# A change to a kernel

A Trainium2 kernel in Tile. Each change is traced through the code before it is run; then its result is given, and at the end why.

## The inputs

From the reference program:

~~~python
D_MODEL = 1024
BATCH = 1
SEQ = 2048
DEPTH = 1
GRID_W = 64
CTX_LEN = 256
N_HEADS_A = 8
HEAD_DIM_A = 128
WIDTH_A = N_HEADS_A * HEAD_DIM_A
QKV_CONV = 3
CHUNK = 64
WIDTH_B = 1024
N_GROUPS_B = 8
CONV_B = 3
N_DIR = 2
SPLIT_SIZES = (3 * WIDTH_A, WIDTH_A, 2 * N_DIR * N_HEADS_A, WIDTH_B, WIDTH_B, WIDTH_B, WIDTH_B, D_MODEL, D_MODEL)
IN_COLS = sum(SPLIT_SIZES)
DN_ALPHA = (2.0 * DEPTH) ** 0.25
DN_BETA = (8.0 * DEPTH) ** -0.25
LN_EPS = 1e-5
RMS_EPS = 1e-6
L2_EPS = 1e-6
kernel_name = "hybrid_gdn_shortconv_dit_block"
_first_inputs = setup_inputs
_drawn_inputs = setup_inputs
def setup_inputs(seed: int = 0) -> dict:
    key = jax.random.key(seed)
    ks = jax.random.split(key, 20)
    f32 = jnp.float32
    nrm = lambda k, shape, s: jax.random.normal(k, shape, f32) * s
    dt = jnp.exp(jax.random.uniform(ks[9], (DEPTH, N_DIR, N_HEADS_A), f32, np.log(1e-3), np.log(1e-1)))
    return {
        "x": nrm(ks[0], (BATCH, SEQ, D_MODEL), 1.0),
        "c": nrm(ks[1], (BATCH, D_MODEL), 1.0),
        "ctx": nrm(ks[2], (BATCH, CTX_LEN, D_MODEL), 1.0),
        "c_ctx": nrm(ks[3], (D_MODEL,), 1.0),
        "w_mod": nrm(ks[4], (DEPTH, D_MODEL, 3 * D_MODEL), 0.5 * D_MODEL ** -0.5),
        "b_mod": nrm(ks[5], (DEPTH, 3 * D_MODEL), 0.01),
        "w_in": nrm(ks[6], (DEPTH, D_MODEL, IN_COLS), D_MODEL ** -0.5),
        "b_in": nrm(ks[7], (DEPTH, IN_COLS), 0.01),
        "conv_qkv_w": nrm(ks[8], (DEPTH, QKV_CONV, 3 * WIDTH_A), QKV_CONV ** -0.5),
        "a_log": jnp.log(jax.random.uniform(ks[10], (DEPTH, N_DIR, N_HEADS_A), f32, 1.0, 16.0)),
        "dt_bias": dt + jnp.log(-jnp.expm1(-dt)),
        "o_norm_w": 1.0 + nrm(ks[11], (DEPTH, HEAD_DIM_A), 0.01),
        "conv_b_w": nrm(ks[12], (DEPTH, CONV_B, WIDTH_B), CONV_B ** -0.5),
        "conv_b_b": nrm(ks[13], (DEPTH, WIDTH_B), 0.01),
        "w_a": nrm(ks[14], (DEPTH, WIDTH_A, D_MODEL), DN_BETA * WIDTH_A ** -0.5),
        "w_b": nrm(ks[15], (DEPTH, WIDTH_B, D_MODEL), DN_BETA * WIDTH_B ** -0.5),
        "w_out": nrm(ks[16], (DEPTH, D_MODEL, D_MODEL), DN_BETA * D_MODEL ** -0.5),
        "ln_g": 1.0 + nrm(ks[17], (DEPTH, D_MODEL), 0.01),
        "ln_b": nrm(ks[18], (DEPTH, D_MODEL), 0.01),
    }
def setup_inputs(seed=0):
    import zlib
    import numpy as np
    out = dict(_first_inputs(seed))
    spreads = {}
    factors = {'ctx': 8.0,
     'c_ctx': 8.0,
     'b_mod': 8.0,
     'b_in': 8.0,
     'a_log': 8.0,
     'dt_bias': 5.424,
     'o_norm_w': 8.0,
     'conv_b_b': 8.0,
     'ln_g': 5.75,
     'ln_b': 5.802}
    for name, (base, spread) in spreads.items():
        noise = np.random.default_rng([zlib.crc32(name.encode()), seed]).standard_normal(out[name].shape)
        drawn = base * np.exp(spread * noise) if base else spread * noise
        out[name] = __import__('jax').numpy.asarray(drawn.astype(out[name].dtype))
    for name, factor in factors.items():
        out[name] = (out[name] * factor).astype(out[name].dtype)
    return out
def setup_inputs(seed=0):
    import zlib
    import numpy as np
    out = dict(_drawn_inputs(seed))
    spreads = {}
    factors = {'o_norm_w': 200.0,
     'conv_b_b': 200.0,
     'ln_g': 170.495,
     'ln_b': 180.538,
     'conv_b_w': 14.899,
     'w_b': 3.656}
    for name, (base, spread) in spreads.items():
        noise = np.random.default_rng([zlib.crc32(name.encode()), seed]).standard_normal(out[name].shape)
        drawn = base * np.exp(spread * noise) if base else spread * noise
        out[name] = __import__('jax').numpy.asarray(drawn.astype(out[name].dtype))
    for name, factor in factors.items():
        out[name] = (out[name] * factor).astype(out[name].dtype)
    return out
~~~

## The kernel

This version passes the check below. Parts that the changes do not touch are left out, as marked.

~~~python
from contextlib import ExitStack, contextmanager
import concourse.bass as bass
import concourse.tile as tile
from concourse import mybir
from concourse.masks import make_identity
F32 = mybir.dt.float32
FR = mybir.dt.float32r
AF = mybir.ActivationFunctionType
ALU = mybir.AluOpType
PSUM = bass.MemoryType.PSUM
DRAM = bass.MemoryType.DRAM
AXX = mybir.AxisListType.X
P = 128
D = 1024
KT = 8
H = 8
NX = 16
NCH = 18
L2_EPS = 1e-6
RMS_EPS = 1e-6
LN_EPS = 1e-5
DN_ALPHA = 2.0 ** 0.25
NEG = -1.0e30
FILL = lambda i: {-3: 24, -2: 84, -1: 56}[i] if i < 0 else 24 if i < 16 else 24 if i < 25 else 27
JOBS = [("b", t) for t in (1, 2, 0, 3)] + [("a", g) for g in range(4)]
ORDER, LATE = "1675243", "43"
GROUPS = [[6, 7, 8, 9], [4, 5, 10, 11], [2, 3, 12, 13], [0, 1, 14, 15]]
def bc(ap, n):
    return ap.to_broadcast([ap.shape[0], ap.shape[1], n])
class Kern:
    def __init__(self, tc):
        self.tc = tc
# ... lines 33 to 38 stand in the diff
        make_identity(nc, ident)
        self.ident = ident
        def blk(name, pat, sl, n, scale=None, **kw):
            t = pool.tile([P, n], F32, name=name)
            nc.vector.reduce_sum(t, sl(ident.rearrange(pat, **kw)), axis=mybir.AxisListType.XY if n == 1 else AXX)
            return t
        one = lambda name, b, lo, hi: blk(name, "p (a b) -> p a b", lambda v: v[:, :, lo:hi], 1, b=b)
        self.m16 = [one("m16l", 32, 0, 16), one("m16h", 32, 16, 32)]
        self.m32 = [one("m32l", 64, 0, 32), one("m32h", 64, 32, 64)]
        self.m64 = [one("m64l", 128, 0, 64), one("m64h", 128, 64, 128)]
        i16 = pool.tile([P, 16], F32, name="i16")
        nc.vector.reduce_sum(i16, ident.rearrange("p (a b) -> p b a", b=16), axis=AXX)
        self.i16 = i16
        io = tmp.tile([P, 16], F32, name="io16")
        nc.gpsimd.iota(io, pattern=[[1, 16]], base=0, channel_multiplier=0, allow_small_or_imprecise_dtypes=True)
        idx = tmp.tile([P, 1], F32, name="idx16")
        pr = tmp.tile([P, 16], F32, name="pr16")
        nc.vector.tensor_tensor(out=pr, in0=i16, in1=io, op=ALU.mult)
        nc.vector.reduce_sum(idx, pr, axis=AXX)
        self.tri16 = []
        for d, op in ((0, ALU.is_gt), (1, ALU.is_lt)):
            t = pool.tile([P, 16], F32, name=f"tri{d}")
            nc.vector.tensor_scalar(out=t, in0=io, scalar1=idx, scalar2=None, op0=op)
            self.tri16.append(t)
        self.mask = []
        for d in range(2):
            cm, st = (-1, 1) if d == 0 else (1, -1)
            mk = pool.tile([P, P], F32, name=f"mask{d}")
            nc.gpsimd.memset(mk, 0.0)
            nc.gpsimd.affine_select(out=mk, in_=mk, compare_op=ALU.is_ge, fill=NEG, base=0,
                                    pattern=[[st, P]], channel_multiplier=cm)
            self.mask.append(mk)
    def gdn_pools(self, es):
        tc = self.tc
        self.gb = self.pool(es, "gb", 2)
        self.g2 = es.enter_context(tc.tile_pool(name="g2", bufs=2, reuse_waits="tile"))
        self.g1 = es.enter_context(tc.tile_pool(name="g1", bufs=1, reuse_waits="tile"))
        self.pg = es.enter_context(tc.tile_pool(name="pg", bufs=2, space=PSUM, reuse_waits="tile"))
        self.pi = es.enter_context(tc.tile_pool(name="pi", bufs=2, space=PSUM, reuse_waits="tile"))
        self.pst = es.enter_context(tc.tile_pool(name="pst", bufs=2, space=PSUM, reuse_waits="tile"))
        self.S = [self.g1.tile([P, H, P], F32, name=f"S{d}") for d in range(2)]
# ... lines 80 to 86 stand in the diff
    def visit_load_q(self, v):
        if v["latent"]:
            v["qT"] = self.g1.tile([P, H, P], F32, name="qT")
            self.nc.sync.dma_start(v["qT"], v["src"]["qT"])
    def visit_load2(self, v):
        nc, g2, d, ci = self.nc, self.g2, v["d"], v["n"]
        src = v["src"]
        v["kt"] = kt = g2.tile([P, H, P], F32, name="kt")
        nc.sync.dma_start(kt, src["k"])
        v["vh"] = g2.tile([P, H, P], F32, name="vh")
        nc.sync.dma_start(v["vh"], src["v"])
        nc.gpsimd.tensor_tensor(out=kt, in0=kt, in1=bc(v["kd8"].unsqueeze(2), P), op=ALU.mult)
    def visit_decay(self, v):
        nc, g2, d, ci = self.nc, self.g2, v["d"], v["n"]
        gcT = self.gc[:, ci, d * 8:d * 8 + 8]
        cj = self.cc[:, ci, d * 8:d * 8 + 8]
        gcb = v["gcb"]
        gl = gcb[:, :, 127 if d == 0 else 0]
        t8 = g2.tile([P, 8], F32, name="t8", bufs=4)
        nc.vector.scalar_tensor_tensor(out=t8, in0=gcT, scalar=-1.0, in1=gl, op0=ALU.mult, op1=ALU.add)
        nc.vector.tensor_scalar(out=t8, in0=t8, scalar1=0.0, scalar2=None, op0=ALU.min)
        yield
        v["kd8"] = kd8 = g2.tile([P, 8], F32, name="kd8", bufs=4)
        nc.scalar.activation(out=kd8, in_=t8, func=AF.Exp)
        v["d8"] = d8 = g2.tile([P, 8], F32, name="d8", bufs=4)
        nc.scalar.activation(out=d8, in_=gl, func=AF.Exp)
        if v["latent"]:
            v["qd"] = qd = g2.tile([P, H, P], F32, name="qd", bufs=3)
            nc.scalar.activation(out=qd, in_=gcb, func=AF.Exp)
        yield
        nc.vector.tensor_tensor(out=kd8, in0=kd8, in1=cj, op=ALU.mult)
# ... lines 118 to 123 stand in the diff
        yield
        nc.vector.tensor_tensor(out=gcb, in0=gcb, in1=bc(cj.unsqueeze(2), P), op=ALU.mult)
    def gram_load(self, v, name):
        v[name] = self.g2.tile([P, H, P], F32, name=name, bufs=3)
        if v["again"]:
            self.nc.sync.dma_start(v[name], v["keep"][name])
    def gram(self, v, name, rhs):
        nc = self.nc
        N, kT, keep = v[name], v["kT"], v["keep"][name]
        if v["again"]:
            nc.vector.tensor_tensor(out=N, in0=N, in1=v["gcb"], op=ALU.mult)
            return
        for g in range(2):
            hs = slice(4 * g, 4 * g + 4)
            kk = self.pg.tile([P, 4, P], F32, name="gram")
            for h in range(4 * g, 4 * g + 4):
                nc.tensor.matmul(kk[:, h - 4 * g, :], kT[:, h, :], rhs[:, h, :], start=True, stop=True)
            if v["latent"]:
                kc = self.g1.tile([P, 4, P], F32, name="zat", bufs=2)
                nc.scalar.copy(out=kc, in_=kk)
                nc.scalar.dma_start(keep[:, hs], kc)
            nc.vector.tensor_tensor(out=N[:, hs], in0=kk, in1=v["gcb"][:, hs], op=ALU.mult)
    def inv_base(self, v):
        nc, g2, d, N = self.nc, self.g2, v["d"], v["N"]
        v["n32"] = n32 = g2.tile([P, H, 32], F32, name="n32")
        for g in range(4):
            s = slice(32 * g, 32 * g + 32)
            nc.scalar.mul(out=n32[s], in_=N[s, :, s], mul=-1.0)
        yield
        n16 = g2.tile([P, H, 16], F32, name="n16")
        rows = lambda t: t.unsqueeze(1).to_broadcast([P, H, 16])
        nc.scalar.mul(out=n16, in_=n32[:, :, 0:16], mul=self.m16[0])
        yield
        nc.vector.scalar_tensor_tensor(out=n16, in0=n32[:, :, 16:32], scalar=self.m16[1], in1=n16, op0=ALU.mult, op1=ALU.add)
        nc.vector.tensor_tensor(out=n16, in0=n16, in1=rows(self.tri16[d]), op=ALU.mult)
        R = g2.tile([P, H, 16], F32, name="R16")
        nc.gpsimd.tensor_copy(out=R, in_=rows(self.i16))
        order = list(range(0, 15) if d == 0 else range(15, 0, -1))
        left = lambda j: slice(j + 1, 16) if d == 0 else slice(0, j)
        def row(j):
            c = left(j)
            w = c.stop - c.start
            t = g2.tile([P, H * 15], F32, name="rb", bufs=3)[:, 0:H * w].rearrange("p (h c) -> p h c", c=w)
            nc.vector.stream_shuffle(t, n16[:, :, c], [j] * 16 + [16 + j] * 16)
            return t
        yield
        nxt = row(order[0])
        for i, j in enumerate(order):
            t, c = nxt, left(j)
            nc.vector.tensor_tensor(out=t, in0=t, in1=bc(R[:, :, j:j + 1], c.stop - c.start), op=ALU.mult)
            if i < 14:
                nxt = row(order[i + 1])
            nc.vector.tensor_tensor(out=R[:, :, c], in0=R[:, :, c], in1=t, op=ALU.add)
            yield
        v["r32"] = r32 = g2.tile([P, H, 32], F32, name="r32")
        for hf in range(2):
            nc.scalar.mul(out=r32[:, :, 16 * hf:16 * hf + 16], in_=R, mul=self.m16[hf])
        yield
        v["r32t"] = r32t = g2.tile([P, H, 32], F32, name="r32t")
        nc.vector.transpose(self.fl(r32t), self.fl(r32))
    @staticmethod
    def fl(t):
        return t.rearrange("p h c -> p (h c)")
    def inv_w16(self, v):
        nc = self.nc
        wp = self.pi.tile([P, H, 32], F32, name="pinv")
        for h in range(H):
            for g in range(4):
                s = slice(32 * g, 32 * g + 32)
                nc.tensor.matmul(wp[s, h, :], v["n32"][s, h, :], v["r32t"][s, h, :], start=True, stop=True)
        v["w16"] = self.g2.tile([P, H, 32], F32, name="w16", bufs=1)
        with self.tc.high_priority(100):
            nc.scalar.copy(out=v["w16"], in_=wp)
# ... lines 197 to 220 left out
    def inv_w32(self, v):
# ... lines 222 to 227 left out
        for _, p2 in self.blocks(v["d"], 32):
            with self.tc.high_priority(100):
                nc.scalar.copy(out=w32[p2], in_=wp[p2])
    def inv_d32(self, v):
# ... lines 232 to 242 left out
        for p1, _ in blks:
# ... lines 244 to 266 left out
    def st_ks(self, v):
# ... lines 268 to 271 left out
        for g in range(2):
            ps = self.pst.tile([P, 4, P], F32, name="pst")
            for h in range(4 * g, 4 * g + 4):
                nc.tensor.matmul(ps[:, h - 4 * g, :], v["kT"][:, h, :], S[:, h, :], start=True, stop=True)
# ... lines 276 to 278 left out
    def st_v(self, v, g):
# ... lines 280 to 283 left out
        v["v2", g] = v2 = self.g2.tile([P, 4, P], F32, name="v2")
        with self.tc.high_priority(100):
            nc.scalar.copy(out=v2, in_=ps)
    def st_o(self, v, g):
        nc, S, v2 = self.nc, self.S[v["d"]], v["v2", g]
        if v["latent"]:
            po = self.pst.tile([P, 4, P], F32, name="pst")
            for h in range(4 * g, 4 * g + 4):
                j = h - 4 * g
                nc.tensor.matmul(po[:, j, :], v["qd"][:, h, :], S[:, h, :], start=True, stop=False)
                nc.tensor.matmul(po[:, j, :], v["QK"][:, h, :], v2[:, j, :], start=False, stop=True)
            v["o_cb"][0](g, po)
    def st_u(self, v, g):
        nc, S, v2 = self.nc, self.S[v["d"]], v["v2", g]
        pu = self.pst.tile([P, 4, P], F32, name="pst")
        for h in range(4 * g, 4 * g + 4):
            nc.tensor.matmul(pu[:, h - 4 * g, :], v["kt"][:, h, :], v2[:, h - 4 * g, :], start=True, stop=True)
# ... lines 301 to 306 left out
    def load_w(self, w, m):
        parts = [self.wp.tile([P, KT, P], FR, name=n) for n in ("wh", "wl")]
        for t, src in zip(parts, self.w_d[w][m]):
            self.nc.sync.dma_start(t.bitcast(F32), src)
        return parts
# ... lines 312 to 321 left out
    def build(self, I, out):
        tc, nc, es = self.tc, self.nc, self.es
        self.I = I
        x2 = I["x"][0]
        self.w_in = I["w_in"][0]
        es.enter_context(tc.tile_pool(name="edge", bufs=1, side="right")).tile([P, 24], F32, name="edge")
# ... lines 328 to 338 left out
        self.w_d = {w: [[dt(f"{w}{p}d{m}", [P, KT, P]) for p in "hl"] for m in range(8)] for w in ("w_b", "w_a")}
        self.za_d = [dt(f"zad{i}", [4, P, H, P]) for i in range(4)]
        self.ga_d = [dt(f"gad{i}", [H, P, 512]) for i in range(4)]
        self.gb_d = [dt(f"gbd{i}", [H, P, 512]) for i in range(4)]
        self.mb_d = [dt(f"mbd{i}", [H, P, 512]) for i in range(4)]
        self.mg_d = [dt(f"mgd{i}", [H, P, 512]) for i in range(4)]
        self.ya_d = [dt(f"yad{i}", [H, P, 512]) for i in range(4)]
# ... lines 346 to 361 left out
        e1, eb, ef, e2, ew = (ExitStack() for _ in range(5))
# ... lines 363 to 377 left out
    def pool(self, es, name, bufs=1, **kw):
        return es.enter_context(self.tc.tile_pool(name=name, bufs=bufs, reuse_waits="tile", **kw))
    def projections(self, es, eb, cp):
        nc, I = self.nc, self.I
# ... lines 382 to 432 left out
        with self.tc.manual_schedule(engines={mybir.EngineType.PE}):
            for _ in steps:
# ... lines 435 to 438 left out
        at = None if t else [self.hb[1][2 * b:2 * b + 2] for b in range(4)]
        return [y for b in (0, 2) for y in self.tokens(self.st, [x[b], x[b + 1]], not t, at and at[b:b + 2])]
    def units(self, pair):
# ... lines 442 to 448 left out
        def phase(name, opening):
            def go():
                if "es" in ph:
                    ph["es"].close()
                ph["es"] = ExitStack()
                opening(ph["es"])
            return go
        def add(c0, evac, bias=None):
            out.append(dict(c0=c0, evac=evac, bias=bias))
# ... lines 458 to 473 left out
        def branch(m):
# ... lines 475 to 498 left out
            def evac_z(i, j, src):
# ... lines 500 to 504 left out
                for dst, part in zip(self.yb_d[tts(j)], (yh.bitcast(F32), zs)):
# ... lines 506 to 518 left out
        def open_g(e):
            ph["ev"] = self.pool(e, "eg", 2)
            if pair == 1:
                for i, part in enumerate(self.decays(self.pool(e, "gt"))):
                    part() if i == 0 else self.later(7 * i, part)
        first = len(out)
        for seg, dst in ((5, self.gb_d), (4, self.ga_d), (None, self.za_d)):
            for m in range(0, 8, 2):
                def evac(i, j, src, seg=seg, dst=dst, m=m):
                    b = (24 + m if seg is None else bcol(seg, m)) + i
                    zs = ph["ev"].tile([P, 512], F32, name="c11") if (i, j) == (0, 0) else src
                    if seg is None:
# ... lines 531 to 537 left out
                add(3072 + m * P if seg is None else cols(seg, m), evac)
# ... lines 539 to 557 left out
    def prep_b(self, k):
# ... lines 559 to 561 left out
        put = lambda c, src, eng=None: self.split(*self.B[c, k], src, eng)
        put("1", b11)
        put("3", b22, nc.vector)
        sub(b11, b12, b11)
        put("2", b21)
        sub(b12, b22, b12)
        put("5", b11, nc.vector)
        put("7", b12)
        sub(b12, b22, b11)
        put("6", b12, nc.vector)
        sub(b12, b12, b21)
        put("4", b12)
# ... lines 574 to 584 left out
    def renew(self):
        nc = self.nc
        tiles = {}
# ... lines 588 to 593 left out
        for i, c in enumerate(ORDER):
# ... lines 595 to 598 left out
            yield
    def parts_of_w(self):
# ... lines 601 to 603 left out
        def part(w, m):
# ... lines 605 to 608 left out
            for dst, src in zip(self.w_d[w][m], (hi, lo)):
                nc.sync.dma_start(dst, src.bitcast(F32))
        for i in range(16):
            self.later(4 + 14 * i, lambda i=i: part(("w_b", "w_a")[i // 8], i % 8))
    def gate_rows(self, pool):
# ... lines 614 to 616 left out
        for i in range(17):
# ... lines 618 to 634 left out
            yield
    def strassen(self, units):
# ... lines 637 to 639 left out
        def load(u):
            u["raw"] = []
            for kh in range(2):
                raw = ap.tile([P, 4, 256], F32, name=f"raw{kh}", bufs=2)
                nc.sync.dma_start(raw, self.w_in[512 * kh:512 * kh + 512, u["c0"]:u["c0"] + 256].rearrange("(k p) n -> p k n", p=P))
                u["raw"].append(raw)
# ... lines 646 to 666 left out
        def unit(u, nxt):
# ... lines 668 to 677 left out
            def combine(c, ps):
# ... lines 679 to 681 left out
                elif c == "6":
                    nc.vector.tensor_tensor(out=t["u2"], in0=ps, in1=t["u2"], op=ALU.add)
                elif c == "7":
                    t["u3"] = tile("u3")
                    nc.vector.tensor_tensor(out=t["u3"], in0=ps, in1=t["u2"], op=ALU.add)
                elif c == "5":
# ... lines 688 to 690 left out
                elif c == "2":
                    evac(0, 0, ps)
                elif c == "4":
# ... lines 694 to 698 left out
            for j, c in enumerate(ORDER):
# ... lines 700 to 711 left out
                if nxt or c not in "243":
                    post()
                else:
                    self.pending.append(post)
                if "renew" in u:
                    next(u["renew"])
                if nxt:
                    if j == 0:
                        sums(nxt)
                    split(nxt, c)
# ... lines 722 to 726 left out
        yield
        for n, cur in enumerate(units):
            nxt = units[n + 1] if n + 1 < len(units) else None
            if nxt:
                load(nxt)
            unit(cur, nxt)
# ... lines 733 to 736 left out
        self.pending.append(units[-1]["close"])
    def later(self, n, fn):
        self.due.append((self.tick + n, fn))
    def run_due(self):
# ... lines 741 to 743 left out
        for _, fn in now:
            fn()
    def modulation(self, cp, wmp):
        nc, I = self.nc, self.I
# ... lines 748 to 776 left out
        parts = (1, 3, 5)
# ... lines 778 to 784 left out
        pr = [pd.tile([4, 512], F32, name="pd") for _ in range(4)]
        mm = nc.tensor.matmul
        sl = [slice(m * 512, (m + 1) * 512) for m in range(4)]
        for k in range(KT):
            if k in parts:
                wh, wl = (wmp.tile([P, 2048], FR, name=n, bufs=2) for n in ("wmh", "wml"))
                for m in range(4):
                    self.split(wh[:, sl[m]], wl[:, sl[m]], wm[k][:, sl[m]], nc.vector if m % 2 else None)
            for m in range(4):
                if k in parts:
                    mm(pr[m], cr4[:, k, :], wh[:, sl[m]], start=False, stop=False)
                    mm(pr[m][0:2], cr4[:, k, 0:2], wl[:, sl[m]], start=False, stop=False)
                else:
                    mm(pr[m], cs4[:, k, :], wm[k][:, sl[m]], start=(k == 0), stop=(k == KT - 1))
# ... lines 799 to 809 left out
        for m in range(4):
            if m % 2:
                nc.vector.tensor_copy(out=mrow[:, sl[m]], in_=pr[m])
            else:
                nc.scalar.copy(out=mrow[:, sl[m]], in_=pr[m])
# ... lines 815 to 836 left out
    def tokens(self, pool, srcs, act=False, xs=None):
        nc, n = self.nc, len(srcs)
        xs = xs or [[pool.tile([P, D], F32, name="xt", bufs=None if pool is self.st else 2)] for _ in srcs]
# ... lines 840 to 949 left out
    def logits(self, pair):
# ... lines 951 to 956 left out
        for j, parts in enumerate(((("1", 0), ("2", 4)), (("1", 0), ("5", 0), ("3", 4)))):
            ps = self.pd.tile([P, 512], F32, name="pd")
            seq = [(a, b) for c, k0 in parts for k in range(4)
# ... lines 960 to 964 left out
    def decays(self, g1):
        abT = self.abT
        nc, I = self.nc, self.I
        tl = lambda n: g1.tile([P, NCH, 16], F32, name=n)
        tt = nc.vector.tensor_tensor
        ts = lambda o, i, a, op, b=None, op1=None: (nc.vector.tensor_scalar(out=o, in0=i, scalar1=a, scalar2=b, op0=op, op1=op1)
                                                    if op1 is not None else
                                                    nc.vector.tensor_scalar(out=o, in0=i, scalar1=a, scalar2=None, op0=op))
        stt = nc.vector.scalar_tensor_tensor
        rate = g1.tile([P, 16], F32, name="rate")
        dtb = g1.tile([P, 16], F32, name="dtb")
        rows = lambda t: t.unsqueeze(1).to_broadcast([P, NCH, 16])
        xg, y, z, p = tl("xg"), tl("gy"), tl("gz"), tl("gp")
        def logs():
# ... lines 979 to 981 left out
            tt(out=xg, in0=abT[:, :, 0:16], in1=rows(dtb), op=ALU.add)
            stt(out=y, in0=xg, scalar=-1.0, in1=xg, op0=ALU.mult, op1=ALU.max)
            nc.scalar.activation(out=y, in_=y, func=AF.Exp, scale=-1.0)
            ts(z, y, 2.0, ALU.add)
            nc.vector.reciprocal(z, z)
            tt(out=z, in0=z, in1=y, op=ALU.mult)
            tt(out=y, in0=z, in1=z, op=ALU.mult)
            ts(p, y, 1.0 / 17.0, ALU.mult)
            for k in (15, 13, 11, 9, 7, 5, 3):
                stt(out=p, in0=p, scalar=1.0 / k, in1=y, op0=ALU.add, op1=ALU.mult)
            stt(out=p, in0=p, scalar=1.0, in1=z, op0=ALU.add, op1=ALU.mult)
            ts(xg, xg, 0.0, ALU.max)
            stt(out=p, in0=p, scalar=2.0, in1=xg, op0=ALU.mult, op1=ALU.add)
            stt(out=p, in0=p, scalar=-1.0, in1=rows(rate), op0=ALU.mult, op1=ALU.mult)
            nc.scalar.activation(out=y, in_=abT[:, :, 16:32], func=AF.Exp, scale=-1.0)
            ts(y, y, 1.0, ALU.add)
            nc.vector.reciprocal(y, y)
            rk = g1.tile([P, NCH, 8], F32, name="rk")
            ts(rk, self.ssk, L2_EPS, ALU.add)
            nc.vector.reciprocal(rk, rk)
            for d in range(2):
                tt(out=self.cc[:, :, 8 * d:8 * d + 8], in0=y[:, :, 8 * d:8 * d + 8], in1=rk, op=ALU.mult)
        def sums():
            gv = p.rearrange("p c (d h) -> p d c h", d=2)
            cs = self.pt.tile([P, 2, NCH, 8], F32, name="pt")
            for d in range(2):
                tr = g1.tile([P, P], F32, name=f"tri{d}")
                nc.gpsimd.memset(tr, 1.0)
                nc.gpsimd.affine_select(out=tr, in_=tr, compare_op=ALU.is_ge, fill=0.0, base=0,
                                        pattern=[[1 - 2 * d, P]], channel_multiplier=2 * d - 1)
                nc.tensor.matmul(cs[:, d], tr, gv[:, d], start=True, stop=True)
            nc.vector.tensor_copy(out=self.gc.rearrange("p c (d h) -> p d c h", d=2), in_=cs)
            nc.scalar.activation(out=self.ngam, in_=self.gc, func=AF.Exp)
            ts(self.ngam, self.ngam, -1.0, ALU.mult)
        def turn():
            flat = self.gc.rearrange("p c h -> p (c h)")
            for i in range(3):
                tp = self.pt.tile([96, P], F32, name="pt")
                nc.tensor.transpose(tp, flat[:, 96 * i:96 * i + 96], self.ident)
                row = g1.tile([96, P], F32, name="gcrow", bufs=2)
                nc.vector.tensor_copy(out=row, in_=tp)
                nc.sync.dma_start(self.gc_d[6 * i:6 * i + 6, :].rearrange("c (h t) -> (c h) t", t=P), row)
        return [logs, sums, turn]
    def window(self, es, settle):
        tc, nc, I = self.tc, self.nc, self.I
        fa = es.enter_context(tc.tile_pool(name="fa", bufs=1, side="right", reuse_waits="tile"))
        fe = es.enter_context(tc.tile_pool(name="fe", bufs=2, side="right", reuse_waits="tile"))
        self.gk = self.pool(self.ek, "gk", side="right")
        cur = {k: (fa.tile([P, 512], FR, name=f"ah{k}"), fa.tile([P, 512], FR, name=f"al{k}")) for k in range(KT)}
        got = {}
        def fetch(job, k):
            if job[0] == "b":
                for t, src in zip(cur[k], self.yb_d[job[1]]):
                    nc.sync.dma_start(t.bitcast(F32), src[k])
            else:
                got[k] = fe.tile([P, 512], F32, name="yr", bufs=8)
                nc.sync.dma_start(got[k], self.ya_d[job[1]][k])
        def feed(job, k, eng=None):
            if job[0] == "b":
                fetch(job, k)
            else:
                self.split(*cur[k], got.pop(k), eng)
        def ahead(job, m):
            gt = fe.tile([P, 512], F32, name="gt")
            if job[0] == "b":
                nc.sync.dma_start(gt, self.gb_d[job[1]][m])
                return gt, None
            mt = fe.tile([P, 512], F32, name="mt")
            for i, c in enumerate(GROUPS[job[1]][::2]):
                sl = slice((c % 4) * P, (c % 4) * P + 256)
                nc.sync.dma_start(gt[:, 256 * i:256 * i + 256], self.ga_d[c // 4][m][:, sl])
                nc.sync.dma_start(mt[:, 256 * i:256 * i + 256], self.mb_d[c // 4][m][:, sl])
            return gt, mt
        def evac(job, m, ps, gt, mt):
# ... lines 1056 to 1062 stand in the diff
        self.job_at, self.tail = 0, False
        for k in range(KT):
            fetch(jobs[0], k)
        w0 = self.load_w("w_b", 0)
        while self.pending:
            self.pending.pop(0)()
        settle()
        pd = self.pf
        def fillers():
            mm = nc.tensor.matmul
            fed, w = True, [w0]
            for jn, job in enumerate(jobs):
                nxt = jobs[jn + 1] if jn + 1 < len(jobs) else None
                self.job_at = jn
                if self.tail:
                    yield
                while not ready(job):
                    yield True
                W = "w_b" if job[0] == "b" else "w_a"
                if not fed:
                    w = [self.load_w(W, 0)]
                    for k in range(KT):
                        fetch(job, k)
                    if not self.tail:
                        yield True
                    if job[0] == "a":
                        for k in range(KT):
                            feed(job, k, nc.vector if self.tail and k % 2 else None)
                fed = False
                for m in range(8):
                    ps = pd.tile([P, 512], F32, name="pf")
                    wh, wl = w.pop(0)
# ... lines 1095 to 1103 stand in the diff
                    for k in range(KT):
                        ah, al = cur[k]
                        mm(ps, wh[:, k, :], ah, start=(k == 0), stop=False)
                        yield
                        mm(ps, wh[:, k, :], al, start=False, stop=False)
                        yield
                        mm(ps, wl[:, k, :], ah, start=False, stop=(k == KT - 1))
                        if m == 7 and fed:
                            feed(nxt, k, nc.vector if self.tail and k % 2 else None)
                        if k < KT - 1:
                            yield
                    evac(job, m, ps, *end)
                    yield
        def src(d, n):
            tt, b = n // 4, n % 4
            s = dict(kT=self.kT_d[tt][b], k=self.k_d[tt][b], v=self.v_d[tt][b],
                     gc=self.gc_d[n, d * 1024:(d + 1) * 1024].partition_broadcast(P))
            if tt < 4:
                s["qT"] = self.qT_d[tt][b]
            return s
        order = [[16, 17] + list(range(16)), [17, 16] + list(range(15, -1, -1))]
        late = []
        def o_cb(n, again):
            op = {}
            def ahead():
                for g in range(2 if again else 0):
                    op[g] = self.g1.tile([P, 4, P], F32, name="op", bufs=2)
                    nc.sync.dma_start(op[g], self.o_d[n][:, 4 * g:4 * g + 4])
            def cb(g, po):
                hs = slice(4 * g, 4 * g + 4)
                ot = self.g1.tile([P, 4, P], F32, name="ot", bufs=4)
                if not again:
                    nc.scalar.copy(out=ot, in_=po)
                    nc.scalar.dma_start(self.o_d[n][:, hs], ot)
                else:
                    nc.vector.tensor_tensor(out=ot, in0=po, in1=op[g], op=ALU.add)
                    late.append((n, hs, ot))
            return cb, ahead
        vs, seen = [], set()
        for s in range(18):
            for d in range(2):
                n = order[d][s]
                vs.append(dict(d=d, n=n, latent=n < 16, first=s == 0, src=src(d, n), o_cb=o_cb(n, n < 16 and n in seen),
                               again=n < 16 and n in seen,
                               keep=dict(N=self.kk_d[n], QK=self.kq_d[n]) if n < 16 else dict(N=None, QK=None)))
                seen.add(n)
        nv = len(vs)
        fil = fillers()
        def dense(n):
            for _ in range(n):
                if next(fil, None):
                    return
        ET = mybir.EngineType
        with tc.manual_schedule(engines={ET.PE, ET.DVE, ET.Activation, ET.Pool, ET.SP}):
            norms, sol, turned = iter(()), iter(()), []
            def go(it, n=1):
                for _ in range(n):
                    next(it, None)
            def turn():
                for n, parts in turned:
# ... lines 1164 to 1172 stand in the diff
                if v0:
# ... lines 1174 to 1183 stand in the diff
                    self.visit_load2(v1)
                    self.inv_w16(v1)
                if v2 and v2["latent"]:
# ... lines 1187 to 1197 stand in the diff
                    self.st_v(v0, 1)
                go(sol)
                if v1:
                    self.inv_x16(v1)
                go(dec)
# ... lines 1203 to 1208 stand in the diff
                go(sol, 2)
                if v0:
                    self.st_u(v0, 0)
                if v1:
                    self.inv_w32(v1)
                go(dec)
# ... lines 1215 to 1220 stand in the diff
                    turned.append((n, parts))
                go(norms)
                go(sol, 2)
                if i >= -1:
# ... lines 1225 to 1235 stand in the diff
                    self.inv_w64(v1)
                go(norms)
                go(sol, 9)
                go(dec)
                if i < -1:
                    dense(FILL(i) - FILL(i) // 2)
                if v3:
                    self.gram(v3, "N", v3["kT"])
# ... lines 1244 to 1258 stand in the diff
        shp = list(x.shape)
        y = pool.tile(shp, F32, name="nry", bufs=2)
        t = pool.tile(shp, F32, name="nrt", bufs=1)
        I32 = mybir.dt.int32
        nc.vector.tensor_scalar(out=y.bitcast(I32), in0=x.bitcast(I32), scalar1=-0.5, scalar2=float(0x5F3759DF), op0=ALU.mult, op1=ALU.add)
        for _ in range(3):
            nc.vector.scalar_tensor_tensor(out=t, in0=y, scalar=-0.5, in1=y, op0=ALU.mult, op1=ALU.mult)
            nc.vector.tensor_tensor(out=t, in0=t, in1=x, op=ALU.mult)
            nc.vector.scalar_tensor_tensor(out=y, in0=t, scalar=1.5, in1=y, op0=ALU.add, op1=ALU.mult)
        return y
    def norm(self, n, parts):
# ... lines 1270 to 1275 stand in the diff
                nc.scalar.activation(out=jk, in_=o[:, j, :], func=AF.Square, accum_out=ms[:, hs.start + j:hs.start + j + 1])
            yield
        e8 = g2.tile([P, H], F32, name="e8")
        nc.vector.tensor_scalar(out=e8, in0=self.ssq[:, n, :], scalar1=L2_EPS, scalar2=RMS_EPS * P, op0=ALU.add, op1=ALU.mult)
        nc.vector.scalar_tensor_tensor(out=ms, in0=ms, scalar=1.0 / P, in1=e8, op0=ALU.mult, op1=ALU.add)
        ms = self.rsqrt(g2, ms)
        yield
        for hs, o in parts:
            for j in range(4):
                nc.scalar.mul(out=o[:, j, :], in_=o[:, j, :], mul=ms[:, hs.start + j:hs.start + j + 1])
            yield
    def norm_out(self, n, parts):
# ... lines 1288 to 1301 stand in the diff
        wo = I["w_out"][0]
        vec, gp, mm = nc.vector, nc.gpsimd, nc.tensor.matmul
        po = self.pool(es, "po", 6, space=PSUM)
        bo = self.pool(es, "bo")
        self.B = B = {}
        for c in ORDER:
            for k in range(4):
                B[c, k] = bo.tile([P, 512], FR, name=f"oh{c}{k}"), bo.tile([P, 512], FR, name=f"ol{c}{k}")
        bank = lambda: po.tile([P, 512], F32, name="po")
        def go(n):
            for _ in range(n):
                next(fil, None)
        eo = ExitStack()
        gate = self.pool(eo, "og").tile([P, D], F32, name="gate")
        st = self.pool(eo, "ow", 5)
        er = ExitStack()
        rp = self.pool(er, "or")
        rows = rp.tile([3, D], F32, name="rows")
        ones = rp.tile([3, P], F32, name="ones")
        nc.vector.memset(ones, 1.0)
        nc.sync.dma_start(rows[0:2], self.gate_d)
        nc.sync.dma_start(rows[2:3], I["b_mod"][:, 2048:3072])
        go(24)
        for hf in range(2):
            cs = slice(512 * hf, 512 * hf + 512)
            pg = bank()
            mm(pg, ones, rows[:, cs], start=True, stop=True)
            nc.scalar.mul(out=gate[:, cs], in_=pg, mul=0.5)
        er.close()
        def operands():
            b = {}
            def load(k, i):
                j, kk = ((0, k), (1, k), (1, k + 4), (0, k + 4))[i]
                b[k, i] = st.tile([P, 512], F32, name="ow")
                nc.scalar.dma_start(b[k, i], wo[kk * P:kk * P + P, 512 * j:512 * j + 512])
            sub = lambda o, x, y: vec.tensor_tensor(out=o, in0=x, in1=y, op=ALU.subtract)
            for i in range(4):
                load(0, i)
            yield
            for k in range(4):
                b11, b12, b22, b21 = b4 = [b.pop((k, i)) for i in range(4)]
                put = lambda c, src, eng=None: self.split(*B[c, k], src, eng)
                for i, t in enumerate(b4):
                    cs = slice(512, D) if i in (1, 2) else slice(0, 512)
                    (gp if i % 2 else vec).tensor_tensor(out=t, in0=t, in1=gate[:, cs], op=ALU.mult)
                    yield
                if k < 3:
                    for i in range(5 - 4):
                        load(k + 1, i)
                put("1", b11)
                yield
                put("3", b22, vec)
                yield
                sub(b11, b12, b11)
                put("2", b21)
                yield
                sub(b12, b22, b12)
                put("5", b11, vec)
                yield
                put("7", b12)
                yield
                sub(b12, b22, b11)
                put("6", b12, vec)
                yield
                sub(b12, b12, b21)
                put("4", b12)
                yield
                if k < 3:
                    for i in range(5 - 4, 4):
                        load(k + 1, i)
        for _ in operands():
            go(9)
        eo.close()
        units = [(gi, p) for gi in range(4) for p in range(2)]
        pools = [self.pool(es, "o0")]
        A, raw, src = {}, {}, {}
        def load(u):
            gi, p = units[u]
            raw[u] = [pools[u % 2].tile([P, 4, 256], F32, name=f"raw{kh}") for kh in range(2)]
            for kh in range(2):
                nc.sync.dma_start(raw[u][kh], self.mg_d[gi][4 * kh:4 * kh + 4, :, 256 * p:256 * p + 256].rearrange("k p n -> p k n"))
# ... lines 1383 to 1387 left out
        def sums(u, eng):
# ... lines 1389 to 1392 left out
            for e, o, a, b, op in ((eng, s1, a21, a22, ALU.add), (vec, s2, s1, a11, ALU.subtract),
                                   (eng, s3, a11, a21, ALU.subtract), (vec, s4, a12, s2, ALU.subtract)):
                if u or o is not s2:
# ... lines 1396 to 1403 left out
        for _ in fil:
            pass
        ew.close()
        pools.append(self.pool(es, "o1"))
# ... lines 1408 to 1416 left out
        for u, (gi, p) in enumerate(units):
            more = u + 1 < len(units)
            n = GROUPS[gi][2 * p] * P
# ... lines 1420 to 1430 left out
            def put(i, j):
                o = part(t, i, j)
                vec.bn_stats(ls[:, i, j], o)
                left[i] -= 1
                if left[i]:
                    return
                mv = op.tile([P, 2], F32, name="lnmv")
                vec.bn_aggr(mv, ls[:, i].rearrange("p a b -> p (a b)"))
                nc.scalar.activation(out=mv[:, 1:2], in_=mv[:, 1:2], func=AF.Sqrt, bias=self.eps_ln)
                vec.reciprocal(mv[:, 1:2], mv[:, 1:2])
                for j in range(2):
                    cs = slice(512 * j, 512 * j + 512)
                    o = part(t, i, j)
                    stt(out=o, in0=o, scalar=mv[:, 0:1], in1=lng[:, cs], op0=ALU.subtract, op1=ALU.mult)
                    stt(out=o, in0=o, scalar=mv[:, 1:2], in1=lnb[:, cs], op0=ALU.mult, op1=ALU.add)
                    nc.sync.dma_start(out2[n + i * P:n + i * P + P, cs], o)
            kept = {}
            for j, c in enumerate(ORDER):
# ... lines 1449 to 1459 left out
                elif c == "6":
                    tt(out=u2, in0=ps, in1=u2, op=ALU.add)
                elif c == "7":
                    tt(out=u3, in0=ps, in1=u2, op=ALU.add)
                elif c == "5":
                    tt(out=z, in0=ps, in1=u3, op=ALU.add)
                    add_x(1, 1, z)
                    put(1, 1)
                    add_x(0, 1, u2)
                    add_x(1, 0, u3)
                elif c == "2":
                    add_x(0, 0, ps)
                    put(0, 0)
                elif c == "4":
                    tt(out=u3, in0=u3, in1=ps, op=ALU.subtract)
                    put(1, 0)
                else:
                    tt(out=u2, in0=ps, in1=u2, op=ALU.add)
                    put(0, 1)
# ... lines 1479 to 1482 left out
_INS = ["x", "c", "ctx", "c_ctx", "w_mod", "b_mod", "w_in", "b_in", "conv_qkv_w", "a_log", "dt_bias", "o_norm_w",
        "conv_b_w", "conv_b_b", "w_a", "w_b", "w_out", "ln_g", "ln_b"]
# ... lines 1485 to 1500 left out
~~~

## The check

Each version is built for the chip and then run in the instruction-level simulator with its race detector on. The run must end, and the outputs must be finite and agree with the reference within bounds. A version can fail by a data race, a semaphore race, a deadlock, NaN or inf, wrong values, a read of memory that it has not written, or a refusal by the build. The simulator fills memory that was never written with NaN and refuses most reads of bytes that still belong to an earlier tile. Tile gives a tile its slot at its first write; tiles of one tag take their slots in the order in which the code first writes them, while other ready work may be reordered; a deadlock over slots is found when the kernel is built.

## Change 1, to the kernel above

~~~diff
--- before.py
+++ after.py
@@ -33,6 +33,7 @@
         self.nc = tc.nc
         self.es = ExitStack()
         self.due, self.tick, self.phase_of, self.pending, self.tail = [], 0, {}, [], False
+        self.hold = []
     def consts(self, pool, tmp):
         nc = self.nc
         ident = pool.tile([P, P], F32, name="ident")
@@ -80,7 +81,7 @@
     def visit_load(self, v):
         nc, g2 = self.nc, self.g2
         src = v["src"]
-        v["kT"] = self.gk.tile([P, H, P], F32, name="kT", bufs=3)
+        v["kT"] = self.gk.tile([P, H, P], F32, name="kT", bufs=4)
         nc.sync.dma_start(v["kT"], src["kT"])
         v["gcb"] = self.gb.tile([P, H, P], F32, name="gcb")
         nc.sync.dma_start(v["gcb"].rearrange("p h t -> p (h t)"), src["gc"])
@@ -118,6 +119,7 @@
         for h in range(H):
             nc.vector.scalar_tensor_tensor(out=gcb[:, h, :], in0=gcb[:, h, :], scalar=gcT[:, h:h + 1], in1=self.mask[d],
                                            op0=ALU.subtract, op1=ALU.min)
+        yield
         nc.scalar.activation(out=gcb, in_=gcb, func=AF.Exp)
         if v["latent"]:
             nc.gpsimd.tensor_tensor(out=qd, in0=qd, in1=v["qT"], op=ALU.mult)
@@ -1056,7 +1058,8 @@
             nc.vector.scalar_tensor_tensor(out=gt, in0=gt, scalar=1.0, in1=ps, op0=ALU.add, op1=ALU.mult)
             if job[0] == "a":
                 (nc.vector if self.tail else nc.gpsimd).tensor_tensor(out=gt, in0=gt, in1=mt, op=ALU.add)
-            nc.sync.dma_start((self.mb_d if job[0] == "b" else self.mg_d)[job[1]][m], gt)
+            put = lambda: nc.sync.dma_start((self.mb_d if job[0] == "b" else self.mg_d)[job[1]][m], gt)
+            put() if self.tail else self.hold.append(put)
         jobs = JOBS
         done = set()
         ready = lambda j: j[0] == "b" or done.issuperset(GROUPS[j[1]])
@@ -1095,9 +1098,10 @@
                     end = ahead(job, m)
                     if m < 7:
                         w.append(self.load_w(W, m + 1))
-                    elif nxt is not None and ready(nxt):
+                    elif fed:
+                        w.append(self.load_w("w_b" if nxt[0] == "b" else "w_a", 0))
+                    if m == 6 and nxt is not None and ready(nxt):
                         fed = True
-                        w.append(self.load_w("w_b" if nxt[0] == "b" else "w_a", 0))
                         if nxt[0] == "a":
                             for k in range(KT):
                                 fetch(nxt, k)
@@ -1164,9 +1168,16 @@
                     self.norm_out(n, parts)
                     done.add(n)
                 turned.clear()
+            shelf = []
+            def ship(all=False):
+                for fn in shelf + (self.hold if all else []):
+                    fn()
+                shelf[:] = [] if all else self.hold
+                self.hold.clear()
+            self.visit_load(vs[0])
             for i in range(-3, nv):
                 get = lambda k: vs[i + k] if 0 <= i + k < nv else None
-                v0, v1, v2, v3 = get(0), get(1), get(2), get(3)
+                v0, v1, v2, v3, v4 = (get(k) for k in range(5))
                 dec = self.visit_decay(v3) if v3 else iter(())
                 if i < -1:
                     dense(FILL(i) // 2)
@@ -1174,10 +1185,7 @@
                     self.st_ks(v0)
                     v0["o_cb"][1]()
                 if v3:
-                    self.visit_load(v3)
                     self.gram_load(v3, "N")
-                if v2 and v2["latent"]:
-                    self.gram_load(v2, "QK")
                 go(sol, 2)
                 go(norms)
                 if v1:
@@ -1187,11 +1195,14 @@
                     self.gram(v2, "QK", v2["qT"])
                 if i == -1 or v2 and v2["again"] or not v2:
                     dense(8)
-                if v3:
-                    self.visit_load_q(v3)
+                ship()
                 go(sol, 2)
                 if v1:
                     self.inv_d16(v1)
+                if v3:
+                    self.visit_load_q(v3)
+                if v4:
+                    self.visit_load(v4)
                 go(sol)
                 if v0:
                     self.st_v(v0, 0)
@@ -1203,6 +1214,7 @@
                 turn()
                 if i >= -1:
                     dense(4)
+                ship()
                 go(sol, 2)
                 if v0:
                     self.st_o(v0, 0)
@@ -1215,6 +1227,8 @@
                 go(sol, 2)
                 if v0:
                     self.st_o(v0, 1)
+                if v3 and v3["latent"]:
+                    self.gram_load(v3, "QK")
                 if late:
                     n, parts = late[0][0], [late.pop(0)[1:], late.pop(0)[1:]]
                     norms = self.norm(n, parts)
@@ -1225,11 +1239,13 @@
                     dense(4)
                 if v0:
                     self.st_u(v0, 1)
+                go(dec)
                 if v1:
                     self.inv_d32(v1)
+                ship()
+                go(norms)
+                go(sol, 2)
                 go(dec)
-                go(norms)
-                go(sol, 9)
                 if i >= -1:
                     dense(8)
                 if v1:
@@ -1244,15 +1260,18 @@
                     sol = self.inv_base(v3)
                 if i == -1 or v3 and v3["again"] or not v3:
                     dense(8)
+                ship()
                 if v1:
                     self.inv_d64(v1)
                 go(sol, 2)
                 go(norms)
                 if i == -1 or not v3 or not v3["again"]:
                     dense(8)
-                go(sol)
+            ship()
+            ship(True)
             go(norms, 9)
             turn()
+            ship(True)
             return fil
     def rsqrt(self, pool, x):
         nc = self.nc
@@ -1270,6 +1289,9 @@
         nc = self.nc
         g1, g2 = self.g1, self.g2
         ms = g2.tile([P, H], F32, name="ms")
+        self.za = [g1.tile([P, 4, P], F32, name="zat", bufs=2) for _ in parts]
+        for (hs, _), za in zip(parts, self.za):
+            nc.sync.dma_start(za, self.za_d[n // 4][n % 4][:, hs, :])
         for hs, o in parts:
             for j in range(4):
                 jk = g1.tile([P, P], mybir.dt.bfloat16, name="jk")
@@ -1288,14 +1310,12 @@
         nc, g1 = self.nc, self.g1
         gi, = [g for g in range(4) if n in GROUPS[g]]
         sl = slice(GROUPS[gi].index(n) * P, GROUPS[gi].index(n) * P + P)
-        for hs, o in parts:
-            za = g1.tile([P, 4, P], F32, name="zat", bufs=2)
-            nc.sync.dma_start(za, self.za_d[n // 4][n % 4][:, hs, :])
+        for (hs, o), za in zip(parts, self.za):
             tp = self.pg.tile([P, 4, P], F32, name="gram")
             for j in range(4):
                 nc.tensor.transpose(tp[:, j, :], o[:, j, :], self.ident)
             nc.vector.scalar_tensor_tensor(out=za, in0=tp, scalar=self.cvT[:, 104:105], in1=za, op0=ALU.mult, op1=ALU.mult)
-            nc.sync.dma_start(self.ya_d[gi][hs, :, sl].rearrange("h p t -> p h t"), za)
+            self.hold.append(lambda hs=hs, za=za: nc.sync.dma_start(self.ya_d[gi][hs, :, sl].rearrange("h p t -> p h t"), za))
     def final(self, es, ew, x2, out2, fil):
         nc, I = self.nc, self.I
         self.tail = True
~~~

### Trace

1. Hunks in order.
 - `self.hold = []`: a list of deferred stores.
 - `kT` in `gk`: `bufs=3` becomes 4, which adds 8·128·4 = 4096 bytes per partition.
 - `visit_decay`: one more `yield`, before the Exp of `gcb`.
 - `evac`: the `gt` store on SP is put in `hold` unless `tail`.
 - `fillers`: the next job's first weights and its `fed` flag are split. `fed` is set at m == 6 and the load comes at m == 7.
 - Schedule: `shelf`, `ship`, `visit_load(vs[0])` up front, `v4`.
 - The loads `kT`/`gcb`, `QK` and `qT` move, `go(dec)` is placed anew, and `ship()` calls are added.
 - `norm` allocates and loads two `zat` tiles. `norm_out` uses them and defers the `ya_d` stores.

2. `kT`. `visit_load(v4)` comes after `st_ks(v0)`, the last printed reader of v0's `kT`. Live are v1, v2, v3, v4, which is four tiles in four slots. The space growth is 4 KiB and the pool totals are left out, so no sum can be formed.

3. `gcb`, pool `gb`, two slots. At `visit_load(v4)` the printed `gram(v2, "QK", ...)` has already read v2's `gcb`. Live are v3 and v4. For i = -3, v3 = vs[0] was loaded up front and v4 = vs[1] is loaded in the loop. This closes.

4. `visit_decay` has yields after t8, after the Exps, after the mask loop (new) and after the Exp of `gcb`, which gives five segments. `go(dec)` stands after `inv_x16`, after `inv_w32`, after `st_u(v0, 1)`, after the third `ship` group and after `inv_w64`: five calls. The `qT` product is in segment four, and `visit_load_q(v3)` precedes segment one. `gram(v3, "N", ...)` follows segment five. This closes.

5. `QK`, three slots, now loaded for v3 after `st_o(v0, 1)`. v0's tile has had its last read, so v1, v2, v3 fit. Is the saved gram in DRAM before it is read back? The first repeated visit is vs[20] (d=0, s=10, n=8), and n=8 was first seen at vs[19] (d=1, s=9). vs[19] is v2 at i=17, where `gram(v2, "QK", ...)` stores `kq_d[8]`. vs[20] is v3 in that same iteration, and its load is traced later. The dependency is therefore write then read, and Tile orders it.

6. `ship()` without `all` runs the functions in `shelf`, then moves `hold` into `shelf`. A store deferred in `hold` is traced only at the second `ship()` after its `append`. The lambda in `evac` closes over that call's own `gt`, `job`, `m`, and the `norm_out` lambda binds `hs` and `za`, so late binding does no harm. The question is whether a tile tag is needed again before the second `ship()`.

7. `gt` is `fe.tile([P, 512], F32, name="gt")` in pool `fe`, `bufs=2`. One tile is taken per m in `ahead(job, m)`, by a DMA on SP. The steps per m: each k has two yields, plus a third for k < 7, which makes 23. The 24th `next` does the last matmul and `evac`, then yields. So `evac` of m = 0 happens at call 24 and `ahead` of m = 1 at call 25. `evac` of m = 1 is at call 48 and `ahead` of m = 2 at call 49. The first job is ("b", 1), ready, with `tail` False and `fed` True, so there is no early True yield.

8. Calls during i = -3:
 - `dense(FILL(i) // 2)` = 12, calls 1–12.
 - v2 = get(2) is index -1, hence None, so `dense(8)` gives calls 13–20; then `ship()`.
 - The `ship()` after `turn()` and the one after `inv_d32`, all with empty lists. The `dense` calls guarded by `i >= -1` do not run.
 - `dense(FILL(i) - FILL(i) // 2)` = 12, calls 21–32. `evac` 0 at call 24 puts put0 in `hold`; `ahead` 1 at call 25 writes gt1.
 - `ship()` after the N gram: `shelf` was empty, and put0 moves to `shelf` untraced.
 - `dense(8)`, calls 33–40.

9. Start of i = -2: `dense(84 // 2)` = 42, calls 41–82, with no `ship()` before or within it. Call 48 does `evac` 1 and put1 joins `hold`. Call 49 does `ahead` for m = 2 and `nc.sync.dma_start(gt, self.gb_d[...][m])` writes gt2. Two slots are held by gt0 and gt1. gt0's last accessor is put0, still in `shelf`, which is first traced at the next `ship()`, after call 82. Call 73 also writes gt3.

10. Does anything let put0 run ahead of the gt2 load? Both are SP DMAs, and the window is under `tc.manual_schedule(engines={ET.PE, ET.DVE, ET.Activation, ET.Pool, ET.SP})`, so SP keeps code order. gt2 gets its slot at its first write, and that waits until gt0 is released. gt0's release waits for put0. put0 stands behind gt2's load on SP. This is a cycle, and it does not depend on timing. In the old code the store was traced inside `evac`, before the next `ahead`, so no cycle arose.

11. `zat`, pool `g1`, two slots, shared with `kc` in `gram`. Latent first-visit grams end with vs[19] at i = 17, before the first `late` at i = 20, so `kc` does not meet them. At i = 21, `turn()` runs `norm_out` for the i = 20 pair and puts the two `ya_d` stores in `hold`. The following `ship()` only moves them to `shelf`. Then `late` starts a new `norm`, and the `go(norms)` right after `turned.append` writes two new `zat` tiles on SP. Both slots belong to tiles whose stores come at the `ship()` after `inv_d32`. This is a second cycle of the same kind.

12. DRAM order. `done.add(n)` still follows `norm_out`, while the `ya_d` stores may be traced later. A filler that turns ready in between could trace its `fetch` of `ya_d` before the store. This is possible depending on the counts, and it would matter only if the build got through.

13. Weighing. The `kT`, `gcb`, `QK` and decay moves close. The earliest fault is `gt`: at call 49 a third tile is wanted with two slots, and the store that frees one is later on the same in-order SP queue. The `zat` cycle at i = 21 repeats the pattern. Both are slot deadlocks, found when the kernel is built, ahead of any value or unwritten read that step 12 might give. The forecast is a deadlock.

Verdict before the run: it deadlocks (chance of passing: 3 in 100).

### Result

The version deadlocked.

~~~text
DeadlockException: Deadlock detected!
Tile gt_15908 (needed by I-15909, InstDMACopy from kernel.py::1049) is waiting for a slot of tag 'gt' (without tag= or offset=, a tile's tag is its name) of pool 'fe' (bufs=2); all of that tag's slots are held by gt_15802, gt_15857.
If the tiles on a line above must be live at the same time, raise bufs= for their tag or give some of them another tag.
  line 1517, in kernel: with _tile.TileContext(nc) as tc:
~~~

## Trying a fix

Steps 9 and 10 found it: gt_15908 is the third `gt`, gt_15802 and gt_15857 hold both slots, and the freeing store waits in `shelf`. Steps 11 and 12 name the `zat` and `ya_d` slips, mended too. Bounding the deferral needs no SBUF; more `bufs` would.

~~~diff
--- before.py
+++ after.py
@@ -1044,5 +1044,12 @@
             else:
                 self.split(*cur[k], got.pop(k), eng)
+        owed = []
+        def pay(put):
+            if put in owed:
+                owed.remove(put)
+                put()
         def ahead(job, m):
+            while len(owed) > 1:
+                pay(owed[0])
             gt = fe.tile([P, 512], F32, name="gt")
             if job[0] == "b":
@@ -1060,5 +1067,9 @@
                 (nc.vector if self.tail else nc.gpsimd).tensor_tensor(out=gt, in0=gt, in1=mt, op=ALU.add)
             put = lambda: nc.sync.dma_start((self.mb_d if job[0] == "b" else self.mg_d)[job[1]][m], gt)
-            put() if self.tail else self.hold.append(put)
+            if self.tail:
+                put()
+            else:
+                owed.append(put)
+                self.hold.append(lambda: pay(put))
         jobs = JOBS
         done = set()
@@ -1167,5 +1178,5 @@
                 for n, parts in turned:
                     self.norm_out(n, parts)
-                    done.add(n)
+                    self.hold.append(lambda n=n: done.add(n))
                 turned.clear()
             shelf = []
@@ -1230,4 +1241,5 @@
                 if v3 and v3["latent"]:
                     self.gram_load(v3, "QK")
+                ship()
                 if late:
                     n, parts = late[0][0], [late.pop(0)[1:], late.pop(0)[1:]]
~~~

Before each new `gt` load at most one older store is still owed, so the slot it takes has its store ahead of it on SP. The added `ship()` issues both `ya_d` stores before `norm` loads two new `zat` tiles, and `done` grows only after those stores. No tile is added. The remaining risks are the 4 KiB of the fourth `kT`, whose pool total is not printed, and an order cycle through left-out lines. Chance of passing: 82 in 100.

The patched version passed the check.

The run confirms that the build gets through and the outputs agree; the patched version was not run on a chip. The patch cures the slot cycle and keeps the deferral, but a `gt` store now waits at most until the second `ahead` after its `evac`, and the added `ship()` issues the `ya_d` stores sooner. That gt_15908 is the third `gt` is likely from the count, not printed. No run tested the `zat` and `done` hunks alone, so no run shows that either is needed.

## Why change 1 failed

The rule is in the message and the stated slot rule: a tile gets its slot at its first write, so on a queue kept in code order the store that frees a slot has to be traced before the load that takes it. Before the change `evac` traced each `gt` store at once, ahead of the next `ahead`, and `norm_out` traced each `ya_d` store right after its product; that protected both tags.

On a chip. The build stops while the instructions are being ordered, so no program exists and nothing reaches a chip.

The trace in hindsight. The forecast was right. Steps 7 to 10 decided it, and the recount agrees with them.

Step 11's second cycle was not run alone. It follows from the printed code, and the patched version lacks it: the added `ship()` before `if late:` traces the two `ya_d` stores before `norm` writes new tiles. Step 12's doubt was not run alone either. The patched version closes it by holding `done.add(n)` behind the stores. Step 2 left the space sum unformed because pools are left out; the passing run shows that `bufs=4` for `kT` fits in the patched version.

To carry over. When a store is deferred on a queue kept in code order, count the tiles of its tag that are written before the deferred store is really traced, including the long filler runs at the start, and compare that count with `bufs`.
